# A change to a kernel

A Trainium2 kernel in raw Bass. Each change is traced through the code before it is run; then its result is given, and at the end why.

## The inputs

From the reference program:

~~~python
D_MODEL = 1024
BATCH = 1
SEQ = 1024
DEPTH = 2
DEC_BATCH = 8
DEC_SEQ = 4
PAST_LEN = 8192
PAGE_SIZE = 128
MIX_WIDTH = D_MODEL
MLA_DIM = MIX_WIDTH // 2
RWKV_DIM = MIX_WIDTH // 4
CONV_DIM = MIX_WIDTH - MLA_DIM - RWKV_DIM
MLA_HEADS = 8
MLA_V_DIM = MLA_DIM // MLA_HEADS
MLA_NOPE_DIM = 64
MLA_ROPE_DIM = 32
MLA_Q_RANK = 192
MLA_KV_RANK = 128
ROPE_THETA = 10000.0
ATTN_SCALE = (MLA_NOPE_DIM + MLA_ROPE_DIM) ** -0.5
Q_BLOCK = 128
RWKV_HEAD_DIM = 64
RWKV_HEADS = RWKV_DIM // RWKV_HEAD_DIM
DECAY_LORA = 64
ICLR_LORA = 64
GATE_LORA = 128
GN_EPS = 64e-5
CONV_WIDTH = 3
MLA_PROJ = MLA_Q_RANK + MLA_KV_RANK + MLA_ROPE_DIM
RWKV_PROJ = 3 * RWKV_DIM + DECAY_LORA + ICLR_LORA + GATE_LORA
CONV_PROJ = 3 * CONV_DIM
IN_COLS = MLA_PROJ + RWKV_PROJ + CONV_PROJ
N_GROUPS = 4
EXPERTS_PER_GROUP = 8
N_EXPERTS = N_GROUPS * EXPERTS_PER_GROUP
TOP_K = 2
EXPERT_FF = 256
MOE_BLOCK = 128
ALPHA = (2 * DEPTH) ** 0.25
BETA = (8 * DEPTH) ** -0.25
LN_EPS = 1e-5
RMS_EPS = 1e-6
~~~

The reference program's inputs, by name, type and shape:

~~~text
x_prompt: float32 [1, 1024, 1024]
x_sample: float32 [8, 4, 1024]
cache_ckv: float32 [2, 640, 128, 128]
cache_krope: float32 [2, 640, 128, 32]
state_wkv: float32 [2, 8, 4, 64, 64]
state_shift: float32 [2, 8, 1024]
state_conv: float32 [2, 8, 2, 256]
page_table: int32 [8, 64]
ln_in_g: float32 [1024]
ln_in_b: float32 [1024]
w_in: float32 [2, 1024, 2144]
g_qn: float32 [2, 192]
w_uq: float32 [2, 192, 8, 96]
g_kvn: float32 [2, 128]
w_uk: float32 [2, 128, 8, 64]
w_uv: float32 [2, 128, 8, 64]
mu_shift: float32 [2, 1024]
w0: float32 [2, 256]
w_decay: float32 [2, 64, 256]
a0: float32 [2, 256]
w_iclr: float32 [2, 64, 256]
w_gate_out: float32 [2, 128, 256]
k_k: float32 [2, 256]
k_a: float32 [2, 256]
r_k: float32 [2, 4, 64]
lnx_g: float32 [2, 256]
lnx_b: float32 [2, 256]
conv_w: float32 [2, 3, 256]
w_out: float32 [2, 1024, 1024]
ln1_g: float32 [2, 1024]
ln1_b: float32 [2, 1024]
w_group_router: float32 [2, 1024, 4]
b_group_router: float32 [2, 4]
w_expert_router: float32 [2, 1024, 32]
b_expert_router: float32 [2, 32]
w_exp_gate: float32 [2, 32, 1024, 256]
w_exp_up: float32 [2, 32, 1024, 256]
w_exp_down: float32 [2, 32, 256, 1024]
ln2_g: float32 [2, 1024]
ln2_b: float32 [2, 1024]
~~~

## The kernel

This version passes the check below. Parts that the changes do not touch are left out, as marked.

~~~python
from contextlib import ExitStack
import math
import numpy as np
import concourse.bass as bass
from concourse import mybir
F32 = mybir.dt.float32
I32 = mybir.dt.int32
ACT = mybir.ActivationFunctionType
ALU = mybir.AluOpType
AX = mybir.AxisListType
ds = bass.ds
L, D, P = 2, 1024, 128
SEQ, NB, NT = 1024, 8, 4
NPT = SEQ // P
TILES = NPT + 1
WS = NB * NT
TOK = SEQ + WS
# ... lines 18 to 24 left out
RH = 4
# ... lines 26 to 37 stand in the diff
DECAY = -0.5 * float(np.exp(-0.5))
# ... lines 39 to 43 left out
C_ID, C_ONES, C_LT = 0, 128, 256
C_MP, C_MS = 384, 384 + 5 * 64
C_EYE = C_MS + 5 * 32
C_HSEL = C_EYE + 64
C_SEL4 = C_HSEL + 2
C_NEWM = C_SEL4 + 32
C_ROWM = C_NEWM + NB * WS
C_REV = C_ROWM + NB
# ... lines 52 to 73 stand in the diff
R_GQ, R_GKV, R_LXG, R_LXB, R_BR = 0, 192, 320, 576, 832
R_END = 868
def constants():
# ... lines 77 to 82 left out
    for base, chunk in ((C_MP, 64), (C_MS, NT)):
# ... lines 84 to 101 left out
    c[:, C_REV:C_REV + NE] = NE - np.arange(NE)
    tok = i[:, None] + P * np.arange(TILES)[None, :]
# ... lines 104 to 113 stand in the diff
    return c
def rope_tables():
    pos = np.concatenate([np.arange(SEQ), 8192 + np.arange(WS) % NT]).astype(np.float32)
# ... lines 117 to 128 left out
        self.sem, self.count, self.made = sem, {}, 0
    def plan(self, stage, steps):
        for s in steps:
            assert (stage, s) not in self.count, (stage, s)
            self.count[stage, s] = len(self.count) + 1
    def at(self, stage, step):
        return self.count[stage, step]
    def mark(self, stage, step):
        self.made += 1
        assert self.count[stage, step] == self.made, (stage, step, self.count[stage, step], self.made)
        return 1
# ... lines 140 to 168 left out
def plan(T):
    heads = range(NH)
    T["dve"].plan("init", ["zero", "idx"])
    for l in range(L + 1):
# ... lines 173 to 220 left out
        for i in range(NPT + 1):
            if i:
                two = i > 4
# ... lines 224 to 232 left out
        for n in range(TILES):
# ... lines 234 to 241 left out
            if n == TILES - 1:
                T["dve"].plan(("route", l), ["E6"])
# ... lines 244 to 264 stand in the diff
            return ctx.enter_context(nc.semaphore(name))
        T = {n: Track(sem(n + "_done")) for n in "pe act dve pool pe_a act_a dve_a pool_a pe_b act_b dve_b pe_s act_s dve_s".split()}
        plan(T)
        pe_m, act_m, dve_m, pool_m, pe_a, act_a, dve_a, pool_a, pe_b, act_b, dve_b, pe_s, act_s, dve_s = T.values()
        three, four = range(3), range(4)
        consts_in, zero_out = sem("consts_in"), sem("zero_out")
        x_in, y_out, ya_in = ([sem(f"{n}{u}") for u in three] for n in ("x_in", "y_out", "ya_in"))
# ... lines 272 to 275 left out
        mixA_out, mixS_out, mixC_out = sem("mixA_out"), sem("mixS_out"), sem("mixC_out")
        ckv_in, kr_in = [sem(f"ckv_in{u}") for u in four], [sem(f"kr_in{u}") for u in range(2)]
        rcst_in, w_out_s, ln1_in, mixT_in, hx_in, x_out = sem("rcst_in"), sem("w_out_s"), sem("ln1_in"), [sem(f"mixT_in{u}") for u in three], [sem(f"hx_in{u}") for u in three], sem("x_out")
        xb_in, yb_out = [sem("xb_in0"), sem("xb_in1")], sem("yb_out")
        guA_in, dnA_in = ([sem(f"{n}A_in{u}") for u in range(A_SLOTS)] for n in ("gu", "dn"))
        guB_in, dnB_in = ([sem(f"{n}B_in{u}") for u in range(B_SLOTS)] for n in ("gu", "dn"))
        def sb(name, shape, dt=F32, scope=ctx):
            return scope.enter_context(nc.sbuf_tensor(name, shape, dt))
        cst = sb("cst", [P, C_END])
        ident, ones = cst[:, C_ID:C_ID + P], cst[:, C_ONES:C_ONES + P]
        vec, vech, omu = sb("vec", [P, V_END]), sb("vech", [P, 6]), sb("omu", [P, 8])
        rows = sb("rows", [P, R_END])
# ... lines 288 to 290 left out
        snmx, sneg, sden, sdn = sb("snmx", [32, 8]), sb("sneg", [P, 4]), sb("sden", [P, 8]), sb("sdn", [32, 8])
# ... lines 292 to 299 stand in the diff
            c_a, c_b, c_x, c_h = ([sb(f"c_{n}{u}", [P, D], scope=s) for u in three] for n in "abxh")
            lnr = sb("lnr", [P, 2 * D], scope=s)
# ... lines 302 to 327 left out
        with ExitStack() as s:
            w_out = sb("w_out", [P, 8, D], scope=s)
            o_mixT, o_h = ([sb(f"o_{n}{u}", [P, D], scope=s) for u in three] for n in ("mixT", "h"))
# ... lines 331 to 347 stand in the diff
        yt, yt2 = grams[:, 0:256], grams[:, 256:512]
# ... lines 349 to 367 left out
        ps = ctx.enter_context(nc.psum_tensor("ps", [P, 4096], F32))
        pA, pB, pC, pD = (ps[:, 1024 * k:1024 * k + 1024] for k in range(4))
        bank = [ps[:, 512 * k:512 * k + 512] for k in range(8)]
        K, Q = bank[:4], bank[4:]
# ... lines 372 to 374 left out
        def bc(t, shape):
            return t.unsqueeze(len(shape) - 1).to_broadcast(shape)
# ... lines 377 to 386 left out
        xd, mixd, ybd, pd, pm = (scratch[n] for n in ("xd", "mixd", "ybd", "pd", "pm"))
        block = ctx.enter_context(nc.Block())
        @block.sync
        def _(sp):
            def load_layer(l):
                if l:
                    sp.wait_ge(pe_a.sem, pe_a.at(("a", l - 1, NPT - 1), "mixT"))
                    sp.wait_ge(dve_a.sem, dve_a.at(("a", l - 1, NPT - 1), "yn"))
# ... lines 395 to 402 stand in the diff
            def load_state(l):
                for dst, src in ((vec[:], "vec"), (shp[:].rearrange("p f t -> p (f t)"), "shp"), (cvs[:], "cvs")):
                    sp.dma_start(dst, a[src][l]).then_inc(state_in, 16)
# ... lines 406 to 414 stand in the diff
                if l:
# ... lines 416 to 430 left out
            def load_tile(l, i):
                n = l * TILES + (0 if i == NPT else i + 1)
                W = WS if i == NPT else P
                before = None if n == 0 else ("a", l, i - 1) if 0 < i < NPT else ("a", l, NPT) if i == 0 else ("a", l - 1, NPT - 1)
# ... lines 435 to 466 left out
            def begin_output(l):
# ... lines 468 to 476 left out
                for k in range(1, 7):
                    sp.dma_start(w_out[:, k, :], a["w_out"][l][:, D * k:D * k + D]).then_inc(w_out_s, 16)
# ... lines 479 to 482 left out
                sp.dma_start(mixed(i)[:, 4:8, :W], mixC[:, :, :W]).then_inc(mixC_out, 16)
# ... lines 484 to 489 stand in the diff
                if l == 0:
                    load_norm(0)
                    load_state(0)
# ... lines 493 to 539 left out
                for n, i in enumerate(OUT_ORDER):
# ... lines 541 to 546 left out
                    if i == NPT - 1:
                        store_mixA(l, NPT - 1)
                        sp.wait_ge(mixA_out, 16 * NPT * (l + 1))
# ... lines 550 to 553 left out
                    if n >= 3:
# ... lines 555 to 567 stand in the diff
            sp.wait_ge(st_out, 96 * L)
        @block.gpsimd
        def _(pool):
# ... lines 571 to 607 left out
            def later_pages(l, b):
                k = ("satt", l, b)
                if b:
                    pool.wait_ge(pe_b.sem, pe_b.at(("att", l, b - 1), f"pt7.{int(b > 4)}"))
                pages(l, b, 3)
                pool.wait_ge(dve_b.sem, dve_b.at(k, "r0"))
# ... lines 614 to 650 stand in the diff
            def gather(l, t):
                if t >= 3:
                    pool.wait_ge(dve_m.sem, dve_m.at(("norm", l, t - 3), "v"))
                for k, c in enumerate((c_a, c_b)):
                    pool.indirect_dma_start(c[t % 3][:], None, ybd[:], bass.IndirectOffsetOnAxis(ap=dga[:, TILES * k + t:TILES * k + t + 1], axis=0)).then_inc(ya_in[t % 3], 16)
            for t in range(TILES):
                ln_root(("norm", 0, t))
            for l in range(L):
# ... lines 659 to 664 left out
                for i in range(NPT):
# ... lines 666 to 669 left out
                        key_root(l, i + 1)
# ... lines 671 to 702 stand in the diff
                    ln_root(("norm", l + 1, t))
# ... lines 704 to 706 left out
        def _(pe):
            def tr(out, in_, w=P):
                s = w if isinstance(w, slice) else slice(0, w)
                return pe.transpose(out, in_, ident[s, s])
            def mm(out, lhsT, rhs, start, stop):
                return pe.matmul(out, lhsT, rhs, start=start, stop=stop, skip_group_check=True)
            def transposed_rows(l, t):
                W = P if t < NPT else WS
                pe.wait_ge(dve_m.sem, dve_m.at(("norm", l, t), "x"))
# ... lines 716 to 722 stand in the diff
                m.then_inc(pe_m.sem, pe_m.mark(("proj", l), f"h{t}"))
            def feature(l, g, f):
# ... lines 725 to 729 left out
                if f == 0:
                    pe.wait_ge(act_m.sem, act_m.at(("proj", l), f"h{4 * g + 3}"))
# ... lines 732 to 736 left out
            def latent_rows(l, t):
# ... lines 738 to 744 stand in the diff
# ... lines 745 to 748 left out
            def sample_features(l):
                pe.wait_ge(act_m.sem, act_m.at(("proj", l), "h8"))
                pe.wait_ge(act_m.sem, act_m.at(("proj", l), f"F1.{NF - 2}"))
# ... lines 752 to 816 left out
                    pe.wait_ge(dve_a.sem, dve_a.at(self.k, "rows"))
# ... lines 818 to 1099 left out
                        pe.wait_ge(dve_b.sem, dve_b.at(("att", self.l, self.b - 1), "a"))
# ... lines 1101 to 1300 left out
                    m.then_inc(pe_m.sem, pe_m.mark(("lg", l, n), "xT"))
# ... lines 1302 to 1308 left out
                    m.then_inc(pe_m.sem, pe_m.mark(("lg", l, n), "lg"))
            def last_slot(l, w, t):
# ... lines 1311 to 1347 left out
                rank, chosen, before = Q[0], r_t[4], flat(r_sum)
                pe.wait_ge(dve_m.sem, dve_m.at(("route", l), "E6"))
# ... lines 1350 to 1353 left out
                pe.wait_ge(dve_m.sem, dve_m.at(("route", l), "E7"))
                mm(rank[:, 8 * NE:9 * NE], cst[:, C_LT:C_LT + P], chosen[:, 8 * NE:9 * NE], True, False)
                mm(rank[:, 8 * NE:9 * NE], ones, before[:, 8 * NE:9 * NE], False, True)
                mm(rank[:, 7 * NE:8 * NE], ones, before[:, 7 * NE:8 * NE], True, False)
                mm(Q[1][:, 64:64 + NE], ones, before[:, 7 * NE:8 * NE], True, False)
# ... lines 1359 to 1366 stand in the diff
                        pe.wait_ge(dve_m.sem, dve_m.at(("route", l), f"oh{c // 8}"))
# ... lines 1368 to 1394 stand in the diff
                    for c in range(2):
                        m = tr(pC[:, c * P:c * P + P], hid[:, c * P:c * P + P])
                    m.then_inc(pe_m.sem, pe_m.mark(k, f"hT{p}"))
                def dn(p, at):
                    pe.wait_ge(act_m.sem, act_m.at(k, f"hT{p}"))
# ... lines 1400 to 1428 stand in the diff
                sample_tile(l)
# ... lines 1430 to 1435 left out
        def _(act):
            def cp(out, in_):
                return act.activation(out, in_, ACT.Copy)
# ... lines 1439 to 1658 left out
                    act.wait_ge(pe_b.sem, pe_b.at(self.k, "R"))
# ... lines 1660 to 1799 left out
                    act.wait_ge(pe_m.sem, pe_m.at(("lg", l, n), "xT"))
# ... lines 1801 to 1803 left out
                    act.wait_ge(pe_m.sem, pe_m.at(("lg", l, n), "lg"))
# ... lines 1805 to 1834 left out
            def output(l):
                k = ("route", l)
                act.wait_ge(dve_m.sem, dve_m.at(k, "E8"))
                act.activation(r_g[:, 0:36], r_g[:, 0:36], ACT.Exp).then_inc(act_m.sem, act_m.mark(k, "e1"))
# ... lines 1839 to 1847 stand in the diff
                def hT(p):
                    act.wait_ge(pe_m.sem, pe_m.at(k, f"hT{p}"))
# ... lines 1850 to 1876 stand in the diff
# ... lines 1877 to 1893 left out
        def _(dve):
            def tt(out, x, y, op):
                return dve.tensor_tensor(out, x, y, op)
# ... lines 1897 to 1936 left out
            def shift_feature(l, g, f):
                n = g * NF + f
                src, dst = bank[4 + n % 2], stage[n % 4]
# ... lines 1940 to 2286 left out
                    dve.wait_ge(act_b.sem, act_b.at(self.k, "R"))
# ... lines 2288 to 2480 left out
            def choose(l, m, n, step=None):
# ... lines 2482 to 2485 left out
                best, one, two, last = (s[:, TILES * k + i:TILES * k + i + w] for k in range(4))
# ... lines 2487 to 2533 left out
                    done.then_inc(dve_m.sem, dve_m.mark(("route", l), step))
# ... lines 2535 to 2553 left out
                        dve.wait_ge(pe_m.sem, pe_m.at(("lg", l, n - 1), "xT"))
# ... lines 2555 to 2566 left out
            def last_slot(l, w, t):
# ... lines 2568 to 2577 left out
                total = K[3][0:8, P:2 * P]
# ... lines 2579 to 2605 left out
# ... lines 2606 to 2667 stand in the diff
                dve.tensor_reduce(s0, g4, AX.X, ALU.add)
# ... lines 2669 to 2674 left out
                tt(gates[:, 0, :], s2, cst[:, C_VALID:C_VALID + TILES], ALU.mult)
# ... lines 2676 to 2693 stand in the diff
                    dve.wait_ge(act_m.sem, act_m.at(k, f"gu{p}"))
                    dve.scalar_tensor_tensor(gt[:], gt[:], 1.0, pB[:, 0:256], ALU.add, ALU.mult)
                    dve.drain()
# ... lines 2697 to 2711 stand in the diff
            dve.tensor_scalar(flat_idx, flat_idx, 8.0, None, ALU.mult)
            dve.tensor_copy(erow[:], cst[:, C_ROW:C_ROW + 1])
            dve.drain()
            dve.tensor_scalar(flat_idx, flat_idx, cst[:, C_PMOD:C_PMOD + 1], None, ALU.add).then_inc(dve_m.sem, dve_m.mark("init", "idx"))
# ... lines 2716 to 2728 left out
def layout(I):
    g = {k: np.asarray(v) for k, v in I.items()}
    A = {}
# ... lines 2732 to 2762 left out
    A["shp"] = sh.reshape(L, P, -1)
    cv = np.zeros((L, P, 2, NB, 6), np.float32)
# ... lines 2765 to 2771 stand in the diff
    A["cache_kr"] = g["cache_krope"].reshape(L * POOL * 8, KP * RR)
    pages = np.repeat(g["page_table"].reshape(NB * 4, 16), 8, axis=1).T
# ... lines 2774 to 2777 left out
OUTS = {"y": (TILES * P, D), "ckv": (L * TOK, KR), "kr": (L * TOK, RR), "wkv_p": (L, P, 128), "sh_p": (L, P, 8), "cv_p": (L, P, 2, 2),
        "sh_s": (L, P, 256), "wkv_s": (L, P, 1024), "cv_s": (L, P, 96)}
def kernel(**inputs):
# ... lines 2781 to 2786 left out
    scratch = {n: nc.dram_tensor(n, s, t).ap() for n, s, t in
# ... lines 2788 to 2791 left out
    R = {n: np.asarray(r["out_" + n]) for n in OUTS}
# ... lines 2793 to 2807 left out
    return tuple(np.ascontiguousarray(v) for v in out)
~~~

## The check

Each version is built for the chip and then run in the instruction-level simulator with its race detector on. The run must end, and the outputs must be finite and agree with the reference within bounds. A version can fail by a data race, a semaphore race, a deadlock, NaN or inf, wrong values, a read of memory that it has not written, or a refusal by the build. The simulator fills memory that was never written with NaN and refuses most reads of bytes that still belong to an earlier tile.

## Change 1, to the kernel above

~~~diff
--- before.py
+++ after.py
@@ -26,12 +26,12 @@
 SCALE = (64 + 32) ** -0.5
 ALPHA = (2 * L) ** 0.25
 NE, FF, BLK = 32, 256, 64
-NBLK = -(-TOK * 2 // BLK) - 1 + NE
-NPAIR = NBLK // 2
-CAP = NBLK * BLK
-A_SLOTS, B_SLOTS = 2, 4
-SLOT, SLOT0 = 6144, 0
+assert (2 * TOK - 2) // BLK <= NE
+CAP = NE * P
+SLOT, A_PLACES, B_PLACES = 6144, (2, 3), (4, 5, 6, 0, 1)
+A_SLOTS, B_SLOTS = len(A_PLACES), len(B_PLACES)
 SKIP = L * NE * P
+NOROW = 2048
 BIG = 1e30
 LOW = -3e38
 KP = 16
@@ -52,22 +52,23 @@
 C_VALID = C_REV + NE
 C_PMOD = C_VALID + TILES
 C_MH = C_PMOD + 1
-C_OWNA, C_OWNB, C_PREVB = (C_MH + 1 + NPAIR * k for k in range(3))
-C_ROW = C_PREVB + NPAIR
+C_OWN, C_TO_A = C_MH + 1, C_MH + 1 + NE
+C_ROW = C_TO_A + NE
 C_SEG = C_ROW + 1
 C_SEG4 = C_SEG + 2 * P
-C_END = C_SEG4 + WS
-Q_COL, Q_PAIR, Q_BLK = 0, P, P + NPAIR + 1
+C_QUAD = C_SEG4 + WS
+C_END = C_QUAD + 1
 NCB = -(-TOK // BLK)
-Q_TOK = Q_BLK + NCB
+Q_COL, Q_BLK, Q_FIRST = 0, P, P + NCB - 1
+Q_TOK = Q_FIRST + NE
 Q_END = Q_TOK + 2 * TILES
 def routing_constants():
     c = np.zeros((P, Q_END), np.float32)
-    c[:, Q_COL:Q_COL + P] = np.arange(P) - P
-    c[:, Q_PAIR:Q_PAIR + NPAIR + 1] = P * np.arange(NPAIR + 1)
-    c[:, Q_BLK:Q_BLK + NCB] = BLK * np.arange(NCB)
+    c[:, Q_COL:Q_COL + P] = np.arange(P)
+    c[:, Q_BLK:Q_BLK + NCB - 1] = BLK * np.arange(1, NCB)
+    c[:, Q_FIRST:Q_FIRST + NE] = P * np.arange(NE)
     tok = np.arange(P)[:, None] + P * np.arange(TILES)[None]
-    c[:, Q_TOK:Q_END] = np.tile(np.where(tok < TOK, tok, 0), (1, 2))
+    c[:, Q_TOK:Q_END] = np.tile(tok - NOROW, (1, 2))
     return c
 V_MU, V_W0, V_A0, V_KK, V_KA, V_RK, V_CW = 0, 8, 10, 12, 14, 16, 18
 V_END = 24
@@ -104,10 +105,9 @@
     c[:, C_VALID:C_VALID + TILES] = tok < TOK
     c[:, C_PMOD] = i % 8
     c[:, C_MH] = -0.5
-    pair = np.arange(NPAIR)
-    c[:, C_OWNA:C_OWNA + NPAIR] = SLOT0 + SLOT * (pair % A_SLOTS)
-    c[:, C_OWNB:C_OWNB + NPAIR] = SLOT0 + SLOT * (A_SLOTS + pair % B_SLOTS)
-    c[:, C_PREVB:C_PREVB + NPAIR] = SLOT0 + SLOT * (A_SLOTS + (pair - 1) % B_SLOTS)
+    in_b, in_a = (SLOT * np.array([places[e % len(places)] for e in range(NE)]) for places in (B_PLACES, A_PLACES))
+    c[:, C_OWN:C_OWN + NE], c[:, C_TO_A:C_TO_A + NE] = in_b, in_a - in_b
+    c[:, C_QUAD] = 4 * NOROW + i // 32
     c[:, C_ROW] = i
     c[:, C_SEG:C_SEG + 2 * P] = np.arange(2 * P) % CH != 0
     c[:, C_SEG4:C_SEG4 + WS] = np.arange(WS) % NT != 0
@@ -244,21 +244,19 @@
             T["dve"].plan(("out", l, n), ["h1", "v", "x"])
             T["pool"].plan(("out", l, n), ["rstd"])
         T["pe"].plan(("lg", l, NPT), ["xT", "lg"])
-        T["pe"].plan(("route", l), ["rank", "be", "part", "ids"])
+        T["pe"].plan(("route", l), ["rank", "part", "ids"])
         T["act"].plan(("route", l), ["e1", "e2"])
-        T["dve"].plan(("route", l), ["E7", "E8", "diag", "rows", "oh0", "oh1", "part", "ids"])
-        T["pe"].plan(("moe", l), ["xT0", "gu0", "xT1"])
-        T["act"].plan(("moe", l), ["xT0", "gu0", "xT1"])
-        T["dve"].plan(("moe", l), ["hid0"])
-        for p in range(NPAIR):
-            T["pe"].plan(("moe", l), ([f"dn{p - 1}"] if p else []) + [f"hT{p}"] + ([f"gu{p + 1}"] if p + 1 < NPAIR else []) +
-                         ([f"xT{p + 2}"] if p + 2 < NPAIR else []))
-            T["act"].plan(("moe", l), ([f"dn{p - 1}"] if p else []) + [f"hT{p}"] + ([f"gu{p + 1}"] if p + 1 < NPAIR else []) +
-                          ([f"xT{p + 2}"] if p + 2 < NPAIR else []))
-            T["dve"].plan(("moe", l), ([f"yb{p - 1}"] if p else []) + ([f"hid{p + 1}"] if p + 1 < NPAIR else []))
-        T["pe"].plan(("moe", l), [f"dn{NPAIR - 1}"])
-        T["act"].plan(("moe", l), [f"dn{NPAIR - 1}"])
-        T["dve"].plan(("moe", l), [f"yb{NPAIR - 1}"])
+        T["dve"].plan(("route", l), ["E7", "E8", "oh0", "oh1", "part", "ids", "rows"])
+        T["pe"].plan(("moe", l), ["gu0"])
+        T["act"].plan(("moe", l), ["gu0"])
+        T["dve"].plan(("moe", l), ["xT0", "xT1", "hid0", "xT2"])
+        for p in range(NE):
+            T["pe"].plan(("moe", l), ([f"dn{p - 1}"] if p else []) + [f"hT{p}"] + ([f"gu{p + 1}"] if p + 1 < NE else []))
+            T["act"].plan(("moe", l), ([f"dn{p - 1}"] if p else []) + [f"hT{p}"] + ([f"gu{p + 1}"] if p + 1 < NE else []))
+            T["dve"].plan(("moe", l), ([f"yb{p - 1}"] if p else []) + ([f"hid{p + 1}"] if p + 1 < NE else []) + ([f"xT{p + 3}"] if p + 3 < NE else []))
+        T["pe"].plan(("moe", l), [f"dn{NE - 1}"])
+        T["act"].plan(("moe", l), [f"dn{NE - 1}"])
+        T["dve"].plan(("moe", l), [f"yb{NE - 1}"])
 def build(nc, a, o, scratch):
     with ExitStack() as ctx:
         def sem(name):
@@ -292,8 +290,8 @@
         smg, sdg, fade = sb("smg", [P, 5, 5]), sb("sdg", [P, 4]), sb("fade", [P, 4])
         pidx = sb("pidx", [P, 2, 32], I32)
         dga = sb("dga", [P, 2 * TILES], I32)
-        idall = sb("idall", [P, NPAIR], I32)
-        rowA, rowB, offA = sb("rowA", [P, NPAIR], I32), sb("rowB", [P, NPAIR], I32), sb("offA", [1, NPAIR], I32)
+        idall = sb("idall", [P, 4 * NE], I32)
+        rowA, offA = sb("rowA", [P, NE], I32), sb("offA", [1, NE], I32)
         erow = sb("erow", [P, 1])
         bns, lnt = sb("bns", [P, 2, 12]), sb("lnt", [P, 2, 4])
         with ExitStack() as s:
@@ -331,17 +329,18 @@
             o_x, o_xT, lnr1 = sb("o_x", [P, D], scope=s), sb("o_xT", [P, D], scope=s), sb("lnr1", [P, 2 * D], scope=s)
             wr, lg = sb("wr", [P, 8, 36], scope=s), sb("lg", [P, TILES, 36], scope=s)
             r_t = [sb(f"r_t{k}", [P, 288], scope=s) for k in range(12)]
-            r_pos, r_cnt, r_be = sb("r_pos", [P, 6 * TILES], scope=s), sb("r_cnt", [P, NE, NCB], scope=s), sb("r_be", [64, 64], scope=s)
-            r_page, r_col = sb("r_page", [P, 2 * TILES, NPAIR + 1], scope=s), sb("r_col", [P, 2 * TILES, P], scope=s)
-            r_own, rcst = sb("r_own", [P, 2 * TILES, NPAIR], scope=s), sb("rcst", [P, Q_END], scope=s)
+            r_pos, r_cnt, r_n64 = sb("r_pos", [P, 14 * TILES], scope=s), sb("r_cnt", [P, NE, NCB], scope=s), sb("r_n64", [P, 2 * TILES, NCB - 1], scope=s)
+            r_k, r_col = sb("r_k", [P, 2 * TILES, NE], scope=s), sb("r_col", [P, 2 * TILES, P], scope=s)
+            r_own, rcst = sb("r_own", [P, 2 * TILES, NE], scope=s), sb("rcst", [P, Q_END], scope=s)
             r_e, r_sum = sb("r_e", [P, 2, TILES * NE], scope=s), sb("r_sum", [P, TILES, NE], scope=s)
-            r_part, r_g = sb("r_part", [P, P], scope=s), sb("r_g", [P, 36 + 5 * TILES], scope=s)
+            r_who = sb("r_who", [P, NE, NE], scope=s)
+            r_part, r_g = sb("r_part", [P, 4 * P], scope=s), sb("r_g", [P, 36 + 5 * TILES], scope=s)
         with ExitStack() as s:
             xb = [sb(f"xb{k}", [P, D], scope=s) for k in range(2)]
-            xbT, yb = sb("xbT", [P, D], scope=s), sb("yb", [P, D], scope=s)
+            xbT, yb = [sb(f"xbT{k}", [P, D], scope=s) for k in range(2)], sb("yb", [P, D], scope=s)
             gt, hid, hidT = (sb(n, [P, 256], scope=s) for n in ("gt", "hid", "hidT"))
             w_slots = sb("w_slots", [P, (A_SLOTS + B_SLOTS) * SLOT], scope=s)
-        wA, wB = ([w_slots[:, SLOT * k:SLOT * k + SLOT] for k in r] for r in (range(A_SLOTS), range(A_SLOTS, A_SLOTS + B_SLOTS)))
+        wA, wB = ([w_slots[:, SLOT * k:SLOT * k + SLOT] for k in places] for places in (A_PLACES, B_PLACES))
         X = [grams[:, 512 * k:512 * k + 512].rearrange("p (h t) -> p h t", h=4) for k in range(10)]
         gD, gDT, gX, gXT, gN, gM, gB, gK, gR, gRT = X
         wukT = grams[0:64, 0:8 * KR]
@@ -395,8 +394,7 @@
                     sp.wait_ge(st_out, 96 * l)
                     sp.wait_ge(act_s.sem, act_s.at(("sfin", l - 1), "a"))
                     sp.wait_ge(dve_b.sem, dve_b.at(("att", l - 1, NPT - 1), "a"))
-                if l:
-                    load_state(l)
+                    sp.wait_ge(pe_m.sem, pe_m.at(("moe", l - 1), f"dn{NE - 1}"))
                 for dst, src in ((flat(wuqn), "wuqn"), (flat(wuqr), "wuqr"), (wuk[:], "wuk"), (wuv[:], "wuv"),
                                  (wlora[:], "wlora"), (wgate[:], "wgate")):
                     sp.dma_start(dst, a[src][l]).then_inc(w_mix_in, 16)
@@ -406,9 +404,9 @@
                 sp.dma_start(rows[:], a["rows"][l:l + 1].to_broadcast([P, R_END])).then_inc(state_in, 16)
             def load_norm(l):
                 if l:
-                    sp.wait_ge(act_m.sem, act_m.at(("moe", l - 1), f"dn{NPAIR - 1}"))
-                    sp.wait_ge(dve_m.sem, dve_m.at(("moe", l - 1), f"yb{NPAIR - 1}"))
-                    sp.wait_ge(yb_out, 16 * NPAIR * l)
+                    sp.wait_ge(act_m.sem, act_m.at(("moe", l - 1), f"dn{NE - 1}"))
+                    sp.wait_ge(dve_m.sem, dve_m.at(("moe", l - 1), f"yb{NE - 1}"))
+                    sp.wait_ge(yb_out, 16 * NE * l)
                 gb = ("ln_in", 0) if l == 0 else ("ln2", l - 1)
                 sp.dma_start(lnr[:], a[gb[0]][gb[1]:gb[1] + 1].to_broadcast([P, 2 * D])).then_inc(lnr_in, 16)
             def load_w_in(l):
@@ -484,6 +482,33 @@
             def store_mixA(l, i):
                 sp.wait_ge(dve_b.sem, dve_b.at(("att", l, i), "a"))
                 sp.dma_start(mixed(i)[:, 0:4, :], mixA[:]).then_inc(mixA_out, 16)
+            def load_gu(l, e):
+                sp.dma_start(wB[e % B_SLOTS][:, 0:4096], a["w_gu"][l * NE + e]).then_inc(guB_in[e % B_SLOTS], 16)
+            def load_dn(l, e):
+                sp.dma_start(wB[e % B_SLOTS][:, 4096:SLOT], a["w_dn"][l * NE + e]).then_inc(dnB_in[e % B_SLOTS], 16)
+            def first_experts(l):
+                sp.wait_ge(pe_b.sem, pe_b.at(("att", l, NPT - 1), "R"))
+                sp.wait_ge(act_b.sem, act_b.at(("att", l, NPT - 1), "R"))
+                sp.wait_ge(dve_b.sem, dve_b.at(("att", l, NPT - 1), "a"))
+                sp.wait_ge(mixA_out, 16 * NPT * (l + 1))
+                for e in three:
+                    load_gu(l, e)
+                    load_dn(l, e)
+                sp.wait_ge(pe_m.sem, pe_m.at(("out", l, NPT - 1), "q1"))
+                load_gu(l, 3)
+                load_dn(l, 3)
+                sp.wait_ge(pe_m.sem, pe_m.at(("lg", l, NPT), "lg"))
+                sp.wait_ge(x_out, 16 * TILES * (l + 1))
+                load_gu(l, 4)
+                load_dn(l, 4)
+            def later_experts(l):
+                for e in range(B_SLOTS, NE):
+                    sp.wait_ge(pe_m.sem, pe_m.at(("moe", l), f"gu{e - B_SLOTS}"))
+                    load_gu(l, e)
+                    sp.wait_ge(pe_m.sem, pe_m.at(("moe", l), f"dn{e - B_SLOTS}"))
+                    load_dn(l, e)
+                    if e == 16 and l + 1 < L:
+                        load_state(l + 1)
             sp.dma_start(cst[:], a["cst"]).then_inc(consts_in, 16)
             sp.dma_start(flat(pidx), a["pidx"]).then_inc(consts_in, 16)
             for l in range(L):
@@ -555,13 +580,12 @@
                         sp.wait_ge(dve_m.sem, dve_m.at(("out", l, n - 3), "x"))
                     sp.dma_start(o_h[u][:], y_dram[i * P:i * P + P]).then_inc(hx_in[u], 16)
                 sp.dma_start(rcst[:], a["rcst"]).then_inc(rcst_in, 16)
-                sp.wait_ge(dve_m.sem, dve_m.at(("route", l), "rows"))
-                if l + 1 < L:
-                    sp.wait_ge(act_m.sem, act_m.at(("moe", l), "dn8"))
-                    load_layer(l + 1)
+                first_experts(l)
+                later_experts(l)
                 load_norm(l + 1)
                 if l + 1 < L:
                     load_w_in(l + 1)
+                    load_layer(l + 1)
             for u in three:
                 sp.wait_ge(y_out[u], 16 * 3 * (L + 1))
             sp.wait_ge(rows_out, 32 * TILES * L)
@@ -614,37 +638,22 @@
                 ropes(l, b, 2)
                 pool.wait_ge(dve_b.sem, dve_b.at(k, "r1"))
                 ropes(l, b, 3)
+            x_quarters = xd.rearrange("t (r c) -> (t r) c", r=4)
             def rows_in(l, p):
-                if p >= NPAIR:
-                    return
                 if p >= 2:
-                    pool.wait_ge(pe_m.sem, pe_m.at(("moe", l), f"xT{p - 2}"))
-                pool.indirect_dma_start(xb[p % 2][:], None, xd[:], bass.IndirectOffsetOnAxis(ap=idall[:, p:p + 1], axis=0)).then_inc(xb_in[p % 2], 16)
+                    pool.wait_ge(dve_m.sem, dve_m.at(("moe", l), f"xT{p - 2}"))
+                for q in four:
+                    pool.indirect_dma_start(xb[p % 2][:, 256 * q:256 * q + 256], None, x_quarters, bass.IndirectOffsetOnAxis(ap=idall[:, NE * q + p:NE * q + p + 1], axis=0),
+                                            bounds_check=4 * TOK - 1, oob_is_err=False).then_inc(xb_in[p % 2], 16)
             def fetch(dst, src, row, p, in_):
                 pool.indirect_dma_start(dst, None, src, bass.IndirectOffsetOnAxis(ap=row[:, p:p + 1], axis=0),
                                         bounds_check=SKIP - 1, oob_is_err=False).then_inc(in_, 16)
             w_gu, w_dn = (a[w].rearrange("e p n -> (e p) n") for w in ("w_gu", "w_dn"))
-            def guB(l, p):
-                if p >= NPAIR:
-                    return
-                if p >= B_SLOTS:
-                    pool.wait_ge(pe_m.sem, pe_m.at(("moe", l), f"gu{p - B_SLOTS + 1}"))
-                fetch(wB[p % B_SLOTS][:, 0:4096], w_gu, rowB, p, guB_in[p % B_SLOTS])
             def guA(l, p):
-                if p >= NPAIR:
-                    return
                 if p >= A_SLOTS:
                     pool.wait_ge(pe_m.sem, pe_m.at(("moe", l), f"gu{p - A_SLOTS}"))
                 fetch(wA[p % A_SLOTS][:, 0:4096], w_gu, rowA, p, guA_in[p % A_SLOTS])
-            def dnB(l, p):
-                if p >= NPAIR:
-                    return
-                if p >= B_SLOTS:
-                    pool.wait_ge(pe_m.sem, pe_m.at(("moe", l), f"dn{p - B_SLOTS + 1}"))
-                fetch(wB[p % B_SLOTS][:, 4096:SLOT], w_dn, rowB, p, dnB_in[p % B_SLOTS])
             def dnA(l, p):
-                if p >= NPAIR:
-                    return
                 if p >= A_SLOTS:
                     pool.wait_ge(pe_m.sem, pe_m.at(("moe", l), f"dn{p - A_SLOTS}"))
                 fetch(wA[p % A_SLOTS][:, 4096:SLOT], w_dn, rowA, p, dnA_in[p % A_SLOTS])
@@ -671,32 +680,20 @@
                     head_root(l, i)
                 for i in range(TILES):
                     ln_root(("out", l, i))
-                pool.wait_ge(dve_m.sem, dve_m.at(("route", l), "rows"))
-                guB(l, 0)
-                guA(l, 0)
                 pool.wait_ge(dve_m.sem, dve_m.at(("route", l), "ids"))
                 pool.wait_ge(x_out, 16 * TILES * (l + 1))
                 rows_in(l, 0)
+                pool.wait_ge(dve_m.sem, dve_m.at(("route", l), "rows"))
+                guA(l, 0)
                 rows_in(l, 1)
-                guB(l, 1)
                 guA(l, 1)
-                dnB(l, 0)
                 dnA(l, 0)
-                guB(l, 2)
-                dnB(l, 1)
-                dnA(l, 1)
-                rows_in(l, 2)
-                guA(l, 2)
-                guB(l, 3)
-                rows_in(l, 3)
-                for c in range(NPAIR):
-                    dnB(l, c + 2)
-                    if c:
-                        dnA(l, c + 1)
-                    guB(l, c + 4)
-                    guA(l, c + 3)
-                    rows_in(l, c + 4)
-                pool.wait_ge(yb_out, 16 * NPAIR * (l + 1))
+                for p in range(2, NE):
+                    rows_in(l, p)
+                    guA(l, p)
+                    dnA(l, p - 1)
+                dnA(l, NE - 1)
+                pool.wait_ge(yb_out, 16 * NE * (l + 1))
                 for t in three:
                     gather(l + 1, t)
                 for t in range(TILES):
@@ -716,7 +713,7 @@
                 if t >= 2:
                     pe.wait_ge(act_m.sem, act_m.at(("proj", l), f"h{t - 2}"))
                 elif l:
-                    pe.wait_ge(act_m.sem, act_m.at(("moe", l - 1), f"dn{NPAIR - 1}"))
+                    pe.wait_ge(act_m.sem, act_m.at(("moe", l - 1), f"dn{NE - 1}"))
                 at = 1024 * (t % 2)
                 for k in range(8):
                     m = tr(ps[:, at + k * P:at + k * P + W], c_h[t % 3][:W, k * P:k * P + P], W)
@@ -738,7 +735,7 @@
                 if t >= 2:
                     pe.wait_ge(act_m.sem, act_m.at(("proj", l), f"M{t - 2}"))
                 elif l:
-                    pe.wait_ge(dve_m.sem, dve_m.at(("moe", l - 1), f"yb{NPAIR - 1}"))
+                    pe.wait_ge(dve_m.sem, dve_m.at(("moe", l - 1), f"yb{NE - 1}"))
                 W = P if t < NPT else WS
                 if t == 0:
                     pe.wait_ge(w_in_s[4], 16 * (l + 1))
@@ -1359,8 +1356,6 @@
                 pe.wait_ge(dve_m.sem, dve_m.at(("route", l), "E8"))
                 mm(rank[:, 7 * NE:8 * NE], cst[:, C_LT:C_LT + P], chosen[:, 7 * NE:8 * NE], False, True)
                 mm(Q[1][:, 64:64 + NE], ones, chosen[:, 7 * NE:8 * NE], False, True).then_inc(pe_m.sem, pe_m.mark(("route", l), "rank"))
-                pe.wait_ge(dve_m.sem, dve_m.at(("route", l), "diag"))
-                mm(Q[1][:, 0:64], ones[0:64], r_be[:], True, True).then_inc(pe_m.sem, pe_m.mark(("route", l), "be"))
                 for c in range(2 * TILES):
                     g = 32 * (c % 4)
                     if c in (0, 8):
@@ -1368,27 +1363,21 @@
                     m = mm(Q[2][g:g + 32, 0:P], r_own[:, c, :], r_col[:, c, :], c < 4, c >= 2 * TILES - 4)
                 m.then_inc(pe_m.sem, pe_m.mark(("route", l), "part"))
                 pe.wait_ge(dve_m.sem, dve_m.at(("route", l), "part"))
-                mm(Q[3][:, 0:NPAIR], r_part[:], cst[:, C_SEL4:C_SEL4 + 32], True, True).then_inc(pe_m.sem, pe_m.mark(("route", l), "ids"))
+                for q in four:
+                    m = mm(Q[3][:, 32 * q:32 * q + 32], r_part[:, P * q:P * q + P], cst[:, C_SEL4:C_SEL4 + 32], True, True)
+                m.then_inc(pe_m.sem, pe_m.mark(("route", l), "ids"))
             def experts(l):
                 k = ("moe", l)
-                def xT(p):
-                    pe.wait_ge(xb_in[p % 2], 16 * (l * (NPAIR // 2) + p // 2 + 1))
-                    if p:
-                        pe.wait_ge(act_m.sem, act_m.at(k, f"xT{p - 1}"))
-                    else:
-                        pe.wait_ge(dve_m.sem, dve_m.at(("route", l), "ids"))
-                    for c in range(8):
-                        m = tr(pA[:, c * P:c * P + P], xb[p % 2][:, c * P:c * P + P])
-                    m.then_inc(pe_m.sem, pe_m.mark(k, f"xT{p}"))
                 def slot_of(p):
                     return pe.value_load(offA[0:1, p:p + 1], min_val=0, max_val=(A_SLOTS + B_SLOTS - 1) * SLOT)
                 def gu(p, at):
-                    pe.wait_ge(act_m.sem, act_m.at(k, f"xT{p}"))
-                    pe.wait_ge(guB_in[p % B_SLOTS], 16 * (l * (NPAIR // B_SLOTS) + p // B_SLOTS + 1))
-                    pe.wait_ge(guA_in[p % A_SLOTS], 16 * (l * (NPAIR // A_SLOTS) + p // A_SLOTS + 1))
+                    pe.wait_ge(dve_m.sem, dve_m.at(k, f"xT{p}"))
+                    pe.wait_ge(guB_in[p % B_SLOTS], 16 * (l * len(range(p % B_SLOTS, NE, B_SLOTS)) + p // B_SLOTS + 1))
+                    pe.wait_ge(guA_in[p % A_SLOTS], 16 * (l * (NE // A_SLOTS) + p // A_SLOTS + 1))
+                    x = xbT[p % 2]
                     for c in range(8):
-                        mm(pB[64:128, 0:512], xbT[:, c * P + 64:c * P + P], wB[p % B_SLOTS][:, 512 * c:512 * c + 512], c == 0, c == 7)
-                        m = mm(pB[0:64, 0:512], xbT[:, c * P:c * P + 64], w_slots[:, ds(at + 512 * c, 512)], c == 0, c == 7)
+                        mm(pB[64:128, 0:512], x[:, c * P + 64:c * P + P], wB[p % B_SLOTS][:, 512 * c:512 * c + 512], c == 0, c == 7)
+                        m = mm(pB[0:64, 0:512], x[:, c * P:c * P + 64], w_slots[:, ds(at + 512 * c, 512)], c == 0, c == 7)
                     m.then_inc(pe_m.sem, pe_m.mark(k, f"gu{p}"))
                 def hT(p):
                     pe.wait_ge(dve_m.sem, dve_m.at(k, f"hid{p}"))
@@ -1400,29 +1389,26 @@
                     if p:
                         pe.wait_ge(act_m.sem, act_m.at(k, f"dn{p - 1}"))
                         pe.wait_ge(dve_m.sem, dve_m.at(k, f"yb{p - 1}"))
-                    pe.wait_ge(dnB_in[p % B_SLOTS], 16 * (l * (NPAIR // B_SLOTS) + p // B_SLOTS + 1))
-                    pe.wait_ge(dnA_in[p % A_SLOTS], 16 * (l * (NPAIR // A_SLOTS) + p // A_SLOTS + 1))
+                    pe.wait_ge(dnB_in[p % B_SLOTS], 16 * (l * len(range(p % B_SLOTS, NE, B_SLOTS)) + p // B_SLOTS + 1))
+                    pe.wait_ge(dnA_in[p % A_SLOTS], 16 * (l * (NE // A_SLOTS) + p // A_SLOTS + 1))
                     for q in range(2):
                         for c in range(2):
                             w = 4096 + 1024 * c + 512 * q
                             mm(pD[64:128, 512 * q:512 * q + 512], hidT[:, c * P + 64:c * P + P], wB[p % B_SLOTS][:, w:w + 512], c == 0, c == 1)
                             m = mm(pD[0:64, 512 * q:512 * q + 512], hidT[:, c * P:c * P + 64], w_slots[:, ds(at + w, 512)], c == 0, c == 1)
                     m.then_inc(pe_m.sem, pe_m.mark(k, f"dn{p}"))
-                xT(0)
+                pe.wait_ge(dve_m.sem, dve_m.at(("route", l), "rows"))
                 at = slot_of(0)
                 gu(0, at)
-                xT(1)
-                for p in range(NPAIR):
+                for p in range(NE):
                     if p:
                         dn(p - 1, slot_of(p - 1))
-                    if p + 1 < NPAIR:
+                    if p + 1 < NE:
                         at = slot_of(p + 1)
                     hT(p)
-                    if p + 1 < NPAIR:
+                    if p + 1 < NE:
                         gu(p + 1, at)
-                    if p + 2 < NPAIR:
-                        xT(p + 2)
-                dn(NPAIR - 1, slot_of(NPAIR - 1))
+                dn(NE - 1, slot_of(NE - 1))
             pe.wait_ge(consts_in, 32)
             for l in range(L):
                 project(l)
@@ -1839,9 +1825,6 @@
                 act.activation(r_g[:, 72:81], r_g[:, 72:81], ACT.Exp).then_inc(act_m.sem, act_m.mark(k, "e2"))
             def experts(l):
                 k = ("moe", l)
-                def xT(p):
-                    act.wait_ge(pe_m.sem, pe_m.at(k, f"xT{p}"))
-                    cp(xbT[:], pA).then_inc(act_m.sem, act_m.mark(k, f"xT{p}"))
                 def gu(p):
                     act.wait_ge(pe_m.sem, pe_m.at(k, f"gu{p}"))
                     act.activation(gt[:], pB[:, 0:256], ACT.Tanh, scale=0.5).then_inc(act_m.sem, act_m.mark(k, f"gu{p}"))
@@ -1850,27 +1833,23 @@
                     cp(hidT[:], pC[:, 0:256]).then_inc(act_m.sem, act_m.mark(k, f"hT{p}"))
                 def dn(p):
                     act.wait_ge(pe_m.sem, pe_m.at(k, f"dn{p}"))
-                    act.wait_ge(yb_out, 16 * (l * NPAIR + p))
+                    act.wait_ge(yb_out, 16 * (l * NE + p))
                     cp(yb[:, 512:1024], pD[:, 512:1024]).then_inc(act_m.sem, act_m.mark(k, f"dn{p}"))
                 def store(p):
                     act.wait_ge(dve_m.sem, dve_m.at(k, f"yb{p}"))
                     act.wait_ge(act_m.sem, act_m.at(k, f"dn{p}"))
                     act.dma_start(ybd[p * P:p * P + P], yb[:]).then_inc(yb_out, 16)
-                xT(0)
                 gu(0)
-                xT(1)
-                for p in range(NPAIR):
+                for p in range(NE):
                     if p:
                         dn(p - 1)
                     hT(p)
                     if p:
                         store(p - 1)
-                    if p + 1 < NPAIR:
+                    if p + 1 < NE:
                         gu(p + 1)
-                    if p + 2 < NPAIR:
-                        xT(p + 2)
-                dn(NPAIR - 1)
-                store(NPAIR - 1)
+                dn(NE - 1)
+                store(NE - 1)
                 for t in three:
                     load_x(l + 1, t)
             for t in three:
@@ -2606,62 +2585,59 @@
             def route(l):
                 k_ = ("route", l)
                 total = Q[1][:, 64:64 + NE]
-                nb, end, first_row = (r_t[10][:, NE * k:NE * k + NE] for k in range(3))
-                ended, blk = r_t[8][0:64, 0:NE], r_t[8][0:64, NE:NE + 1]
                 choose(l, 7, 8, "E7")
                 choose(l, 8, 9, "E8")
+                dve.memset(xb[0][:], 0.0)
+                dve.memset(xb[1][:], 0.0)
                 dve.wait_ge(rcst_in, 16 * (l + 1))
+                more, till, free, nth = (r_t[10][:, NE * k:NE * k + NE] for k in range(4))
+                before, spot = (r_t[11][:, NE * k:NE * k + NE] for k in range(2))
+                k_of, n64, base, late, col, page, left = (r_pos[:, 2 * TILES * k:2 * TILES * k + 2 * TILES] for k in range(7))
+                spots = r_e[:].rearrange("p k (i e) -> p (k i) e", e=NE)
+                wide, blocks = [P, 2 * TILES, NE], rcst[:, Q_BLK:Q_BLK + NCB - 1]
+                def by_expert(x):
+                    return x.unsqueeze(1).to_broadcast(wide)
                 dve.wait_ge(pe_m.sem, pe_m.at(k_, "rank"))
-                tt(r_cnt[:], bc(total, [P, NE, NCB]), rcst[:, Q_BLK:Q_BLK + NCB].unsqueeze(1).to_broadcast([P, NE, NCB]), ALU.is_gt)
-                dve.drain()
-                dve.tensor_reduce(nb, r_cnt[:], AX.X, ALU.add)
-                dve.drain()
-                dve.tensor_tensor_scan(end, ones[:, 0:NE], nb, 0.0, ALU.mult, ALU.add)
-                dve.drain()
-                tt(first_row, end, nb, ALU.subtract)
-                dve.tensor_scalar(ended, end[0:64], cst[0:64, C_ROW:C_ROW + 1], None, ALU.is_le)
-                dve.drain()
-                dve.tensor_scalar(first_row, first_row, float(BLK), None, ALU.mult)
-                dve.tensor_reduce(blk, ended, AX.X, ALU.add)
-                dve.drain()
-                dst = r_t[9][:].rearrange("p (i e) -> p i e", i=TILES)
-                tt(dst, Q[0][:, 0:TILES * NE].rearrange("p (i e) -> p i e", i=TILES), first_row.unsqueeze(1).to_broadcast([P, TILES, NE]), ALU.add)
-                dve.tensor_scalar(r_be[:], ident[0:64, 0:64], blk, None, ALU.mult).then_inc(dve_m.sem, dve_m.mark(k_, "diag"))
-                dve.drain()
-                spots = r_e[:].rearrange("p k (i e) -> p k i e", e=NE)
-                tt(spots, spots, dst.unsqueeze(1).to_broadcast([P, 2, TILES, NE]), ALU.mult)
-                dve.drain()
-                pos, page, col = (r_pos[:, 2 * TILES * k:2 * TILES * k + 2 * TILES] for k in range(3))
-                dve.tensor_reduce(pos, r_e[:].rearrange("p k (i e) -> p (k i) e", e=NE), AX.X, ALU.add)
-                dve.wait_ge(pe_m.sem, pe_m.at(k_, "be"))
-                be = r_t[11][:, 0:NBLK]
-                dve.tensor_copy(be, Q[1][:, 0:NBLK])
-                dve.drain()
-                eA, eB = (be.rearrange("p (j two) -> p j two", two=2)[:, :, k] for k in range(2))
-                sameB, sameP, own, t_a, t_b, t_c = (r_t[11][:, NBLK + NPAIR * k:NBLK + NPAIR * k + NPAIR] for k in range(6))
-                tt(r_page[:], bc(pos, [P, 2 * TILES, NPAIR + 1]), rcst[:, Q_PAIR:Q_PAIR + NPAIR + 1].unsqueeze(1).to_broadcast([P, 2 * TILES, NPAIR + 1]), ALU.is_ge)
-                tt(sameB, eA, eB, ALU.is_equal)
-                dve.memset(sameP[:, 0:1], 0.0)
-                tt(sameP[:, 1:], eA[:, 1:], eB[:, :NPAIR - 1], ALU.is_equal)
-                dve.tensor_scalar(t_b, eB, float(NE), float(SKIP), ALU.is_ge, ALU.mult)
-                dve.scalar_tensor_tensor(t_a, eB, float(P), erow[:].to_broadcast([P, NPAIR]), ALU.mult, ALU.add)
-                dve.drain()
-                tt(own, sameB, sameP, ALU.max)
-                tt(rowB[:], t_a, t_b, ALU.add)
-                dve.tensor_reduce(page, r_page[:], AX.X, ALU.add)
-                dve.scalar_tensor_tensor(t_c, eA, float(P), erow[:].to_broadcast([P, NPAIR]), ALU.mult, ALU.add)
-                dve.drain()
-                tt(sameP, own, sameB, ALU.subtract)
-                dve.scalar_tensor_tensor(rowA[:], own, float(SKIP), t_c, ALU.mult, ALU.add).then_inc(dve_m.sem, dve_m.mark(k_, "rows"))
-                dve.scalar_tensor_tensor(col, page, -float(P), pos, ALU.mult, ALU.add)
-                tt(r_own[:], r_page[:, :, 0:NPAIR], r_page[:, :, 1:NPAIR + 1], ALU.subtract)
-                dve.drain()
-                tt(r_own[:], r_own[:], bc(rcst[:, Q_TOK:Q_END], [P, 2 * TILES, NPAIR]), ALU.mult)
+                tt(r_k[:].rearrange("p (k i) e -> p k i e", k=2), r_e[:].rearrange("p k (i e) -> p k i e", e=NE),
+                   Q[0][:, 0:TILES * NE].rearrange("p (i e) -> p i e", i=TILES).unsqueeze(1).to_broadcast([P, 2, TILES, NE]), ALU.mult)
+                tt(r_cnt[:, :, 0:NCB - 2], bc(total, [P, NE, NCB - 2]), blocks[:, 1:].unsqueeze(1).to_broadcast([P, NE, NCB - 2]), ALU.is_gt)
+                dve.drain()
+                dve.tensor_reduce(k_of, r_k[:], AX.X, ALU.add)
+                dve.tensor_reduce(more, r_cnt[:, :, 0:NCB - 2], AX.X, ALU.add)
+                dve.tensor_scalar(free, total, float(BLK), None, ALU.is_le)
+                dve.drain()
+                tt(r_n64[:], bc(k_of, [P, 2 * TILES, NCB - 1]), blocks.unsqueeze(1).to_broadcast([P, 2 * TILES, NCB - 1]), ALU.is_ge)
+                dve.tensor_tensor_scan(till, ones[:, 0:NE], more, 0.0, ALU.mult, ALU.add)
+                dve.tensor_tensor_scan(nth, ones[:, 0:NE], free, 0.0, ALU.mult, ALU.add)
+                dve.drain()
+                dve.tensor_reduce(n64, r_n64[:], AX.X, ALU.add)
+                tt(before, till, more, ALU.subtract)
+                tt(spot, nth, free, ALU.mult)
+                dve.drain()
+                tt(r_k[:], spots, by_expert(before), ALU.mult)
+                dve.tensor_scalar(spot, spot, 1.0, None, ALU.add)
+                dve.tensor_scalar(late, n64, 2.0, None, ALU.is_ge)
+                dve.scalar_tensor_tensor(col, n64, -float(BLK), k_of, ALU.mult, ALU.add)
+                dve.tensor_scalar(page, n64, 0.0, float(BLK), ALU.is_equal, ALU.mult)
+                dve.drain()
+                dve.tensor_reduce(base, r_k[:], AX.X, ALU.add)
+                tt(col, col, page, ALU.add)
+                dve.tensor_scalar(left, late, -1.0, 1.0, ALU.mult, ALU.add)
+                dve.drain()
+                tt(base, base, n64, ALU.add)
+                tt(spots, spots, bc(left, wide), ALU.mult)
+                dve.drain()
+                tt(base, base, late, ALU.mult)
+                dve.drain()
+                tt(r_k[:], by_expert(spot), bc(base, wide), ALU.is_equal)
+                dve.drain()
+                tt(spots, spots, r_k[:], ALU.add)
+                dve.drain()
+                tt(r_own[:], spots, bc(rcst[:, Q_TOK:Q_END], wide), ALU.mult)
                 for k, (c, e) in enumerate(((0, 8), (8, 2 * TILES))):
                     tt(r_col[:, c:e, :], bc(col[:, c:e], [P, e - c, P]), rcst[:, Q_COL:Q_COL + P].unsqueeze(1).to_broadcast([P, e - c, P]), ALU.is_equal)\
                         .then_inc(dve_m.sem, dve_m.mark(k_, f"oh{k}"))
-                dve.tensor_copy(dga[:], pos)
-                dve.tensor_scalar(erow[:], erow[:], float(NE * P), None, ALU.add)
+                tt(r_who[:], till.unsqueeze(1).to_broadcast([P, NE, NE]), bc(nth, [P, NE, NE]), ALU.is_lt)
                 g4 = r_g[:, 0:36].rearrange("p (i g) -> p i g", g=4)
                 s0, s1, s2, s3, s4 = (r_g[:, 36 + 9 * k:45 + 9 * k] for k in range(5))
                 dve.wait_ge(act_m.sem, act_m.at(k_, "e2"))
@@ -2676,18 +2652,24 @@
                 dve.drain()
                 tt(gates[:, 1, :], gates[:, 0, :], s4, ALU.mult)
                 dve.wait_ge(pe_m.sem, pe_m.at(k_, "part"))
-                dve.tensor_copy(r_part[:], Q[2][:, 0:P]).then_inc(dve_m.sem, dve_m.mark(k_, "part"))
-                dve.tensor_scalar(own, own, -1.0, 1.0, ALU.mult, ALU.add)
-                dve.drain()
-                tt(own, own, cst[:, C_OWNA:C_OWNA + NPAIR], ALU.mult)
-                tt(sameB, sameB, cst[:, C_OWNB:C_OWNB + NPAIR], ALU.mult)
-                tt(sameP, sameP, cst[:, C_PREVB:C_PREVB + NPAIR], ALU.mult)
-                dve.drain()
-                tt(own, own, sameB, ALU.add)
-                dve.drain()
-                tt(offA[:], own[0:1], sameP[0:1], ALU.add)
+                dve.tensor_copy(r_part[:].rearrange("p (q r t) -> p q r t", q=4, r=4), Q[2][:, 0:P].rearrange("p (q t) -> p q t", q=4).unsqueeze(2).to_broadcast([P, 4, 4, 32])).then_inc(dve_m.sem, dve_m.mark(k_, "part"))
+                tt(r_k[:], spots, by_expert(rcst[:, Q_FIRST:Q_FIRST + NE]), ALU.mult)
+                who, has = (r_t[9][:, NE * k:NE * k + NE] for k in range(2))
+                dve.tensor_reduce(who, r_who[:], AX.X, ALU.add)
+                dve.tensor_scalar(has, nth, till[:, NE - 1:NE], None, ALU.is_le)
                 dve.wait_ge(pe_m.sem, pe_m.at(k_, "ids"))
-                dve.tensor_copy(idall[:], Q[3][:, 0:NPAIR]).then_inc(dve_m.sem, dve_m.mark(k_, "ids"))
+                dve.tensor_scalar(idall[:], Q[3][:, 0:4 * NE], 4.0, cst[:, C_QUAD:C_QUAD + 1], ALU.mult, ALU.add).then_inc(dve_m.sem, dve_m.mark(k_, "ids"))
+                dve.tensor_reduce(page, r_k[:], AX.X, ALU.add)
+                tt(has, has, free, ALU.mult)
+                dve.scalar_tensor_tensor(who, who, float(P), erow[:].to_broadcast([P, NE]), ALU.mult, ALU.add)
+                dve.drain()
+                tt(dga[:], page, col, ALU.add)
+                tt(nth, has, cst[:, C_TO_A:C_TO_A + NE], ALU.mult)
+                dve.tensor_scalar(has, has, -float(SKIP), float(SKIP), ALU.mult, ALU.add)
+                dve.tensor_scalar(erow[:], erow[:], float(NE * P), None, ALU.add)
+                dve.drain()
+                tt(offA[:], nth[0:1], cst[0:1, C_OWN:C_OWN + NE], ALU.add)
+                tt(rowA[:], who, has, ALU.add).then_inc(dve_m.sem, dve_m.mark(k_, "rows"))
             def experts(l):
                 k = ("moe", l)
                 def hidden(p, step):
@@ -2697,15 +2679,25 @@
                     dve.scalar_tensor_tensor(hid[:], gt[:], 0.5, pB[:, 256:512], ALU.mult, ALU.mult).then_inc(dve_m.sem, dve_m.mark(k, step))
                 def rows_of(p):
                     dve.wait_ge(pe_m.sem, pe_m.at(k, f"dn{p}"))
-                    dve.wait_ge(yb_out, 16 * (l * NPAIR + p))
+                    dve.wait_ge(yb_out, 16 * (l * NE + p))
                     dve.tensor_copy(yb[:, 0:512], pD[:, 0:512]).then_inc(dve_m.sem, dve_m.mark(k, f"yb{p}"))
+                def xT(p):
+                    dve.wait_ge(xb_in[p % 2], 64 * (l * (NE // 2) + p // 2 + 1))
+                    if p >= 2:
+                        dve.wait_ge(pe_m.sem, pe_m.at(k, f"gu{p - 2}"))
+                    dve.transpose(xbT[p % 2][:].rearrange("p (c i t) -> p i c t", c=8, i=4), xb[p % 2][:].rearrange("p (i c t) -> p i c t", c=8, i=4)).then_inc(dve_m.sem, dve_m.mark(k, f"xT{p}"))
+                xT(0)
+                xT(1)
                 hidden(0, "hid0")
-                for p in range(NPAIR):
+                xT(2)
+                for p in range(NE):
                     if p:
                         rows_of(p - 1)
-                    if p + 1 < NPAIR:
+                    if p + 1 < NE:
                         hidden(p + 1, f"hid{p + 1}")
-                rows_of(NPAIR - 1)
+                    if p + 3 < NE:
+                        xT(p + 3)
+                rows_of(NE - 1)
             dve.memset(stage[4][:], 0.0).then_inc(dve_m.sem, dve_m.mark("init", "zero"))
             dve.wait_ge(consts_in, 32)
             flat_idx = flat(pidx)
@@ -2765,7 +2757,7 @@
     cv[..., 0:2] = g["state_conv"].reshape(L, NB, 2, 2, P).transpose(0, 4, 3, 1, 2)
     A["cvs"] = cv.reshape(L, P, -1)
     A["stS"] = g["state_wkv"].reshape(L, NB, 2, 2, 64, 64).transpose(0, 3, 5, 1, 2, 4).reshape(L, P, -1)
-    A["w_gu"] = np.concatenate([w.reshape(L * NE, 8, P, FF).transpose(0, 2, 1, 3) for w in
+    A["w_gu"] = np.concatenate([w.reshape(L * NE, 4, 8, 32, FF).transpose(0, 1, 3, 2, 4).reshape(L * NE, P, 8, FF) for w in
                                 (g["w_exp_gate"], g["w_exp_up"])], -1).reshape(L * NE, P, 4096)
     A["w_dn"] = g["w_exp_down"].reshape(L * NE, 2, P, D).transpose(0, 2, 1, 3).reshape(L * NE, P, 2048)
     A["cache_ckv"] = g["cache_ckv"].reshape(L * POOL * 8, KP * KR)
~~~

### Trace

1. Hunks in order.
- Constants: 32 pages replace NPAIR. A_PLACES are (2, 3) and B_PLACES are (4, 5, 6, 0, 1). NOROW is 2048, and the routing and owner tables are renewed.
- `plan`: the `be`, `diag` and pe/act `xT` steps go. dve gains `xT` steps, and `rows` moves last.
- Buffers: idall 128 wide, rowB gone, r_n64, r_k and r_who new, two xbT, seven weight slots.
- sync: `load_state` moves into `later_experts`, and `first_experts` is new.
- gpsimd: four quarter gathers per page, and no B fetches.
- tensor: xT gone, four `ids` matmuls, new wait counts.
- scalar: xT gone.
- vector: new routing arithmetic, memsets of xb, `dve.transpose` into xbT.
- layout: w_gu rows permuted.

2. Page arithmetic. NCB is 17, so `blocks` holds 64..1024. For k_of=10, n64=0, col=10+64=74 and the page is its own, the B half. For k_of=70, n64=1 and col=6, the A half. For k_of=130, n64=2, late=1 and base=before+2. The first free expert has nth=1 and spot=2, which matches. A non-free expert has spot 1 and a non-late row has base 0, so neither matches by accident. `late` clears the own entry through `left`. The values are right and drains separate the dependent steps.

3. Indices. Q[2] holds tok-2048 at (g+e, col). r_part repeats each 32 columns over four groups r, so partition 32r+t of Q[3] column 32q+e is the token of column 32q+t, less 2048. `idall` = 4*(tok-2048) + 8192 + r = 4*tok + r. Token 1055 gives at most 4223, equal to `4 * TOK - 1`. An empty place gives 8192+r and is skipped. Skipped rows keep the zeros of the two memsets or older finite rows, so no NaN enters.

4. Transpose. xb[32r+a, 256i+32c+b] goes to xbT[32r+b, 128c+32i+a]. Contraction row 32r+b in chunk c is therefore feature 256r+32c+b. The layout `reshape(L * NE, 4, 8, 32, FF).transpose(0, 1, 3, 2, 4)` orders r, b, c, which agrees. The Trainium skill's Vector page gives the engine 32×32 blocks in SBUF. It shows only a bf16 timing, so an fp32 refusal can be neither shown nor excluded from it.

5. Semaphores. Four gathers add 64 to `xb_in[p % 2]`. Page 0 waits 64, page 2 waits 128, and page 30 waits 64*16. `rows_in(p)` waits `xT{p-2}`, so two pages never share increments in flight. guB_in slot 0 serves e=0,5,..,30, seven loads; slots 2 to 4 serve six each. `len(range(p % B_SLOTS, NE, B_SLOTS))` gives 7,7,6,6,6. A slots have 16 each. xbT reuse waits `gu{p-2}`: xT(2) waits gu0, and hid0 before it already needs gu0. No cycle appears: gu1 needs xT1, not xT2.

6. Where do the weight slots lie? Each of the two scopes is closed, so the expert scope reuses the bytes of the output scope. Offsets from the common base, in bytes per partition: w_out 0..32768; o_mixT 32768..45056; o_h 45056..57344; o_x to 61440; o_xT to 65536; lnr1 to 73728; routing buffers up to about 118356. Expert scope: xb to 8192, xbT to 16384, yb to 20480, gt, hid and hidT to 23552, then slots of 24576. Place 0 is 23552..48128, place 1 is 48128..72704, place 2 starts at 72704, place 3 at 97280 and place 4 at 121856. The persistent total cannot be formed from the printed lines.

7. Places 4, 5, 6 lie above the routing buffers. Their loads wait for attention of tile 7 on pe, act and dve and for `mixA_out`. Whether some other mixing buffer above 121856 is still read depends on omitted lines. Places 2 and 3 are fetched after `rows`, the last routing step of dve, and both pe routing steps precede it.

8. Place 0, expert 3. It is loaded after `sp.wait_ge(pe_m.sem, pe_m.at(("out", l, NPT - 1), "q1"))`. Bytes 23552..48128 hold w_out from inside k=5 through k=7, all three o_mixT, and most of o_h[0]. Is key 7 the last output tile? The plan runs `for n in range(TILES)` with keys `("out", l, n)` and adds E6 at `n == TILES - 1`, which is 8. `mark` asserts that emission follows plan order. Key 8 is therefore emitted after key 7, whatever OUT_ORDER holds. The last logits step is named `("lg", l, NPT)` by the same numbering.

9. So position 8 still follows. Its matmuls read all of w_out and o_mixT[8 % 3 = 2], at 40960..45056, after q1 of position 7. The following sync lines are `load_gu(l, 3)` and `load_dn(l, 3)`. load_gu writes bytes 23552..39936 and load_dn writes 39936..48128. Does an earlier wait cover position 8? The waits before it in `first_experts` are pe_b, act_b and dve_b of attention tile 7 and mixA_out, all of them inputs to the output phase. The wait on `("lg", l, NPT)` comes only after expert 3 is issued. Queue order gives nothing either: the position-8 mixT load is issued earlier, but the skill's DMA page says issue order does not order completion. Nothing orders expert 3's write with position 8's read of w_out and o_mixT.

10. Place 1, expert 4, overlaps o_h, o_x, o_xT and lnr1. It waits for the last logits and for all x_out, which cover the last tile's reads.

11. xb memsets at 0..8192 cover w_out k=0,1. They follow choose for E8, which needs the last logits and so the last output matmuls; this closes.

12. `load_state(l + 1)` at e=16 overwrites vec, shp and cvs. Formerly `sp.wait_ge(st_out, 96 * l)` stood before it; now that wait comes later, in load_layer. If state stores read shp or cvs, their completion is not awaited here. The store lines are left out, so this is a second, weaker race.

13. Weighing. Routing, index and transpose arithmetic agree, and the counts agree. The certain fault is step 9: the DMA for expert 3 waits for the next-to-last output tile while the last one still reads w_out and o_mixT in the same bytes. The race detector should report it in layer 0, before any value is compared. Step 12 has the same kind. The forecast is a data race in SBUF.

Verdict before the run: it fails with a data race (chance of passing: 14 in 100).

### Result

The version failed with a data race.

~~~text
RaceCondition: Single-core race (core 0)
WRITE(w_slots) without proper synchronization with prior op READ(o_mixT2) which is PE instruction #5296, but this WRITE is only synchronized with PE instructions through #5287. The current op is SDMA packets on HWDGE queue of SP (qSPDynamicHW) engines 0,1,2,3,4,5,6,7,8,9,10,11,12,13,14,15 (#173 on engine 0).
Prior Instruction I-9579 :  PE Matmult wait:S[dve_done]>=66 out=[dt.float32@ps_set:[[4096, 128], [1, 512]]] in=[dt.float32@w_out_set:[[8192, 128], [1, 512]], dt.float32@o_mixT2_set:[[1024, 128], [1, 128]]] start_tensor_calc=True stop_tensor_calc=False tile_size=(128, 128) tile_position=(0, 0) 
Current Instruction I-384 :  SP DMACopy out=[dt.float32@w_slots_set+4096:[[43008, 128], [1, 2048]]] in=[dt.float32@in_w_dn_set+786432:[[2048, 128], [1, 2048]]] queue=qSPDynamicHW mode=Copy oob_is_err=True cce_op=AluOpType.bypass single_packet=False ant_dge_precooked=True  update:S[dnB_in3]+=16
~~~

## Why change 1 failed

Another version passed the same check. Against the failing version:

~~~diff
--- before.py
+++ after.py
@@ -494,10 +494,10 @@
                 for e in three:
                     load_gu(l, e)
                     load_dn(l, e)
-                sp.wait_ge(pe_m.sem, pe_m.at(("out", l, NPT - 1), "q1"))
+                sp.wait_ge(pe_m.sem, pe_m.at(("out", l, TILES - 1), "q1"))
                 load_gu(l, 3)
                 load_dn(l, 3)
-                sp.wait_ge(pe_m.sem, pe_m.at(("lg", l, NPT), "lg"))
+                sp.wait_ge(pe_m.sem, pe_m.at(("lg", l, TILES - 1), "lg"))
                 sp.wait_ge(x_out, 16 * TILES * (l + 1))
                 load_gu(l, 4)
                 load_dn(l, 4)
@@ -2657,6 +2657,7 @@
                 who, has = (r_t[9][:, NE * k:NE * k + NE] for k in range(2))
                 dve.tensor_reduce(who, r_who[:], AX.X, ALU.add)
                 dve.tensor_scalar(has, nth, till[:, NE - 1:NE], None, ALU.is_le)
+                dve.drain()
                 dve.wait_ge(pe_m.sem, pe_m.at(k_, "ids"))
                 dve.tensor_scalar(idall[:], Q[3][:, 0:4 * NE], 4.0, cst[:, C_QUAD:C_QUAD + 1], ALU.mult, ALU.add).then_inc(dve_m.sem, dve_m.mark(k_, "ids"))
                 dve.tensor_reduce(page, r_k[:], AX.X, ALU.add)
~~~

`first_experts` loads expert 3 after `pe_m.at(("out", l, NPT - 1), "q1")`. NPT is 8, but the output keys run from 0 to 8, so key 8's matmuls remain. Expert 3 goes to place 0, which shares bytes with the closed output scope.

From the common base, place 0 is bytes 23552 to 48128. Its `load_dn` part starts at element 4096, byte 39936, and ends at 48128. `o_mixT` buffer 8 % 3 = 2 is at 40960 to 45056, inside that part. The message names this pair: I-384 writes `w_slots_set+4096` and updates `dnB_in3`, while I-9579, PE instruction #5296, reads `o_mixT2`. The wait covers PE only through #5287.

The rule comes from the code and the message: a DMA write into reused bytes must be ordered after the last matmul that reads them. The repair's first changed wait uses `TILES - 1`, key 8, and cures the overlap. Its second changed wait is the same key, since NPT equals `TILES - 1`. The repair also adds one `dve.drain()` in `route`. That line acts on the vector engine alone and does not order the expert 3 load against the PE reads.

In the kernel before the change, the Pool weight fetches waited for `("route", l), "rows"`, after all output tiles.

A chip has the same hazard: the DMA page offers the author only a completion semaphore for ordering, and no wait holds this write behind the matmuls. Weights landing early would corrupt `o_mixT2` or `w_out`; the damage depends on timing and was not run.

The trace in hindsight. The forecast was right. Steps 8 and 9 decided it, with the right tile, slot and bytes.

Step 2, "drains separate the dependent steps": false. No drain stands between the write of `r_k` with `Q_FIRST` and `tensor_reduce(page, r_k[:], ...)`; the `ids` wait leads back only to the earlier `part` mark. The `dve.drain()` that the passing version adds stands in this gap.

Step 7, "both pe routing steps": three are planned, `rank`, `part` and `ids`.

Step 12, "this is a second, weaker race": it rested on left-out store lines. The passing version keeps `load_state(l + 1)` at e == 16, and its run reports no race.

That pass also settles step 4's doubt for the build: the fp32 `dve.transpose` is accepted. Step 7's doubt about places 4 to 6 closes in the simulator too.

To carry over. When weight prefetches are moved ahead of a phase whose closed scope shares their bytes, compute each slot's byte range and check that the wait names the last tile's reader: with TILES = NPT + 1, index NPT - 1 is the one before last.
